# A change to a kernel

A Trainium2 kernel in Tile. Each change is traced through the code before it is run; then its result is given, and at the end why.

## The inputs

From the reference program:

~~~python
D_MODEL = 1024
BATCH = 1
SEQ = 512
DEPTH = 2
WINDOWS = (128, 512, 2048)
DILATIONS = (1, 4, 16)
N_GROUPS = 3
HEADS_PER_GROUP = 8
HEAD_DIM = 128
N_ATTN_HEADS = N_GROUPS * HEADS_PER_GROUP
ATTN_OUT_WIDTH = HEADS_PER_GROUP * HEAD_DIM
QKV_WIDTH = N_GROUPS * 3 * HEADS_PER_GROUP * HEAD_DIM
NUM_BUCKETS = 32
MAX_DISTANCE = 2048
LRU_WIDTH = D_MODEL
LRU_BLOCKS = 4
LRU_BLOCK_WIDTH = LRU_WIDTH // LRU_BLOCKS
LRU_CONV_WIDTH = 4
LRU_C = 8.0
D_FF = 3 * D_MODEL
FFN_CONV_WIDTH = 3
RMS_EPS = 1e-6
NEG_INF = -1e30
N_ATTN_LAYERS = (DEPTH + 1) // 2
N_LRU_LAYERS = DEPTH // 2
kernel_name = "hybrid_dilated_attn_rglru_convffn"
_drawn_inputs = setup_inputs
def setup_inputs(seed: int = 0) -> dict:
    key = jax.random.key(seed)
    ks = jax.random.split(key, 32)
    f32 = jnp.float32
    nrm = lambda k, shape, s: jax.random.normal(k, shape, f32) * s
    gain = lambda k: 1.0 + 0.05 * jax.random.normal(k, (DEPTH, D_MODEL), f32)
    a_target = jax.random.uniform(ks[20], (N_LRU_LAYERS, LRU_WIDTH), f32, 0.9, 0.999)
    p = a_target ** (1.0 / LRU_C)
    lam = jnp.log(p) - jnp.log1p(-p)
    return {
        "x": nrm(ks[0], (BATCH, SEQ, D_MODEL), 1.0),
        "norm_mix_pre": gain(ks[1]),
        "norm_mix_post": gain(ks[2]),
        "norm_ffn_pre": gain(ks[3]),
        "norm_ffn_post": gain(ks[4]),
        "rel_bias": nrm(ks[5], (NUM_BUCKETS, N_ATTN_HEADS), 0.5),
        "attn_w_qkv": nrm(ks[6], (N_ATTN_LAYERS, D_MODEL, QKV_WIDTH), D_MODEL ** -0.5),
        "attn_w_o": nrm(ks[7], (N_ATTN_LAYERS, ATTN_OUT_WIDTH, D_MODEL), ATTN_OUT_WIDTH ** -0.5),
        "lru_w_in": nrm(ks[8], (N_LRU_LAYERS, D_MODEL, 2 * LRU_WIDTH), D_MODEL ** -0.5),
        "lru_conv_w": nrm(ks[9], (N_LRU_LAYERS, LRU_CONV_WIDTH, LRU_WIDTH), LRU_CONV_WIDTH ** -0.5),
        "lru_conv_b": nrm(ks[10], (N_LRU_LAYERS, LRU_WIDTH), 0.02),
        "lru_ga_w": nrm(ks[11], (N_LRU_LAYERS, LRU_BLOCKS, LRU_BLOCK_WIDTH, LRU_BLOCK_WIDTH), LRU_BLOCK_WIDTH ** -0.5),
        "lru_ga_b": nrm(ks[12], (N_LRU_LAYERS, LRU_BLOCKS, LRU_BLOCK_WIDTH), 0.02),
        "lru_gx_w": nrm(ks[13], (N_LRU_LAYERS, LRU_BLOCKS, LRU_BLOCK_WIDTH, LRU_BLOCK_WIDTH), LRU_BLOCK_WIDTH ** -0.5),
        "lru_gx_b": nrm(ks[14], (N_LRU_LAYERS, LRU_BLOCKS, LRU_BLOCK_WIDTH), 0.02),
        "lru_lambda": lam,
        "lru_w_out": nrm(ks[15], (N_LRU_LAYERS, LRU_WIDTH, D_MODEL), LRU_WIDTH ** -0.5),
        "ffn_w_up": nrm(ks[16], (DEPTH, D_MODEL, 2 * D_FF), D_MODEL ** -0.5),
        "ffn_conv_w": nrm(ks[17], (DEPTH, FFN_CONV_WIDTH, 2 * D_FF), FFN_CONV_WIDTH ** -0.5),
        "ffn_conv_b": nrm(ks[18], (DEPTH, 2 * D_FF), 0.02),
        "ffn_w_down": nrm(ks[19], (DEPTH, D_FF, D_MODEL), D_FF ** -0.5),
    }
def setup_inputs(seed=0):
    import zlib
    import numpy as np
    out = dict(_drawn_inputs(seed))
    spreads = {}
    factors = {'lru_ga_b': 28.589, 'lru_gx_b': 8.0}
    for name, (base, spread) in spreads.items():
        noise = np.random.default_rng([zlib.crc32(name.encode()), seed]).standard_normal(out[name].shape)
        drawn = base * np.exp(spread * noise) if base else spread * noise
        out[name] = __import__('jax').numpy.asarray(drawn.astype(out[name].dtype))
    for name, factor in factors.items():
        out[name] = (out[name] * factor).astype(out[name].dtype)
    return out
~~~

## The kernel

This version passes the check below. Parts that the changes do not touch are left out, as marked.

~~~python
import math
from contextlib import ExitStack
import numpy as np
import concourse.bass as bass
import concourse.tile as tile
from concourse import mybir
from concourse.masks import make_identity
from concourse._compat import with_exitstack
F32 = mybir.dt.float32
F32R = mybir.dt.float32r
I32 = mybir.dt.int32
AF = mybir.ActivationFunctionType
ALU = mybir.AluOpType
AX = mybir.AxisListType
P = 128
S = 512
D = 1024
KD = D // P
HEADS = 8
HD = 128
D_FF = 3 * D
EPS = 1e-6
NEG = -1e30
BUCKETS = 32
MAX_DISTANCE = 2048
SCALE = HD**-0.5
TOE = 384
W_UNITS = 8
RAW_BUFS = 2
SLOTS = {"gate": 1, "pair": 2}
CHAINS = {"first": 0, "sum": 0, "first1": 1, "add1": 1, "sum1": 1}
GEN_BUFS = 29
TOE_BUFS = 2
CP_PAD = 8
WARM = 14
PAIRS = [(0, None), (1, None), (3, 2), (5, 4), (7, 6), (9, 8), (10, None), (11, None)]
WIDE_STEPS = (1, 2, 2, 2)
TOKEN_PACE = (1, 1, 1, 1, 1, 1, 1, 1)
SHORT_ORDER = [
    ([0, 1], [0, 1, 2]), ([0], [3]), ([2, 3], [0]), ([1], [3]), ([2, 3], [1]), ([2], [2, 3]), ([3], [2, 3]),
]
LAST_ORDER = [
    ([0, 1], [0, 1, 2]), ([2], [0]), ([0], [3]), ([1], [3]), ([3], [0]), ([2, 3], [1]), ([2], [2, 3]), ([3], [2, 3]),
]
VALUE_STEPS = [("l", 1, 1), ("l", 2, 0), ("l", 2, 1), ("l", 3, 0), ("l", 3, 1), ("s", 0, 0)]
VALUE_STEPS += [("s", 0, 2), ("s", 0, 3), ("s", 1, 0), ("s", 1, 1), ("s", 1, 2), ("s", 1, 3)]
def _bucket(dist):
    max_exact = BUCKETS // 2
    d = np.maximum(dist, 1).astype(np.float64)
    large = max_exact + (
        np.log(d / max_exact) / np.log(MAX_DISTANCE / max_exact) * (BUCKETS - max_exact)
    ).astype(np.int32)
    large = np.minimum(large, BUCKETS - 1)
    return np.where(dist < max_exact, dist, large).astype(np.int32)
# ... lines 55 to 58 left out
    rows = [
        np.where((n0 >= 0) & (n0 <= 128), _bucket(np.clip(n0, 0, 128)), BUCKETS),
        np.where((n1 >= 0) & (n1 <= 127), _bucket(np.clip(n1, 0, 127) * 4), BUCKETS),
        np.where((n1 >= 0) & (n1 <= 127) & (n1 % 4 == 0), _bucket(np.clip(n1, 0, 127) // 4 * 16), BUCKETS),
    ]
# ... lines 64 to 103 left out
):
    nc = tc.nc
    ctx.enter_context(tc.manual_schedule())
    cp = ctx.enter_context(tc.tile_pool(name="cp", bufs=1))
    twice = cp.tile([P, CP_PAD], F32, tag="pad", name="pad")
    htp = ctx.enter_context(tc.tile_pool(name="htp", bufs=1))
    wp = ctx.enter_context(tc.tile_pool(name="wp", bufs=W_UNITS))
    gp = ctx.enter_context(tc.tile_pool(name="gp", bufs=GEN_BUFS))
    sp = ctx.enter_context(tc.tile_pool(name="sp", bufs=8))
    pp = ctx.enter_context(tc.tile_pool(name="pp", bufs=8, space=bass.MemoryType.PSUM))
    dp = ctx.enter_context(tc.tile_pool(name="dp", bufs=1, space=bass.MemoryType.DRAM))
    uid = [0]
    def nm(s):
        uid[0] += 1
        return f"{s}{uid[0]}"
    def gen(dt=F32, s="g"):
        return gp.tile([P, 512], dt, tag="g", name=nm(s))
    def psum(s="ps"):
        return pp.tile([P, 512], F32, tag="ps", name=nm(s))
    def small(cols, s="s"):
        return sp.tile([P, cols], F32, tag=f"s{cols}", name=nm(s))
    mm = nc.tensor.matmul
    ident = cp.tile([P, P], F32, tag="ident", name="ident")
    make_identity(nc, ident)
    xs_sb = []
    def load_x(t, cuts=1, src=None):
        xt = htp.tile([P, D], F32, tag="x", name=nm("x"), bufs=8)
        n = D // cuts
        for i in range(cuts):
            c = slice(i * n, (i + 1) * n)
            nc.sync.dma_start(xt[:, c], (x[0, t * P : (t + 1) * P, :] if src is None else src)[:, c])
        return xt
    def gains(*srcs, eng=nc.gpsimd):
        g = cp.tile([P, 2, D], F32, tag="gain", name=nm("gain"))
        for i, (src, layer) in enumerate(srcs):
            row = src[layer]
            eng.dma_start(g[:, i, :], bass.AP(tensor=row.tensor, offset=row.offset, ap=[[0, P], [1, D]]))
        return [g[:, i, :] for i in range(2)]
    def split(hi, lo, raw):
        nc.scalar.activation(hi, raw, AF.Copy)
        nc.vector.tensor_tensor(lo, raw, hi.bitcast(F32), op=ALU.subtract)
    plan = []
    state = {"dma": 0, "cv": 0, "live": 0, "next": 0, "read": 0, "rows": False, "hold": False, "slots": 4}
    raws, units, pieces = {}, {}, []
    sides, first_tiles = [], []
    total = {"busy": [False, False], "open": True, "sum": None}
    def parts_of(kind, raw):
        if kind == "feat":
            return [raw[:, :, m * P : (m + 1) * P] for m in range(2)]
        if kind in CHAINS and not kind.startswith("sum"):
            return []
        if kind == "duo":
            return [raw[:, 4 * i : 4 * i + 4, :] for i in range(2)]
        if kind == "value" or kind in CHAINS and raw.shape[2] == 512:
            return [raw[:, 2 * i : 2 * i + 2, :] for i in range(2)]
        if kind in SLOTS:
            return raw
        if kind == "rows":
            return [raw[:, i : i + 1, :] for i in range(2)]
        return [raw]
    def pump(limit=2, now=False):
        for _ in range(limit):
            while not pieces and state["cv"] < state["dma"]:
                i = state["cv"]
                pieces.extend((i, j, u) for j, u in enumerate(parts_of(plan[i][0], raws.pop(i))))
                state["cv"] += 1
            if pieces and state["live"] < W_UNITS:
                i, j, raw = pieces.pop(0)
                last = not pieces
                hi, lo = (
                    wp.tile([P] + list(raw.shape[1:]), F32R, tag=t, name=nm("w" + t)) for t in ("hi", "lo")
                )
                if i < 2 or now:
                    low_parts()
                    h = raw.shape[1] // 2
                    cuts = [(slice(None), slice(0, h)), (slice(None), slice(h, 2 * h))]
                    if raw.shape[1] == 1:
                        cuts = [(slice(None), slice(0, 1), slice(n, n + 512)) for n in (0, 512)]
                    for c in cuts:
                        split(hi[c], lo[c], raw[c])
                    if last:
                        done_reading(i)
                else:
                    nc.scalar.activation(hi, raw, AF.Copy)
                    low_parts()
                    late.append((i, j, lo, raw, hi, last))
                units[i, j] = (hi, lo)
                state["live"] += 1
            loads()
    late = []
    def low_parts():
        for i, _, lo, raw, hi, last in late:
            nc.vector.tensor_tensor(lo, raw, hi.bitcast(F32), op=ALU.subtract)
            if last:
                done_reading(i)
        late.clear()
    def done_reading(i):
        kind = plan[i][0]
        if kind in CHAINS:
            total["busy"][CHAINS[kind]] = False
        elif kind in SLOTS:
            state["slots"] += SLOTS[kind]
        else:
            state["read"] += 1
    def loads():
        while state["dma"] < len(plan):
            kind = plan[state["dma"]][0]
            if kind in CHAINS:
                full = total["busy"][CHAINS[kind]] or not total["open"]
            elif kind in SLOTS:
                full = state["slots"] < SLOTS[kind]
            else:
                full = state["dma"] - state["read"] >= RAW_BUFS
            if full:
                break
            load()
    def add_up(i, kind, cols, srcs):
        first, n = kind.startswith("first"), CHAINS[kind]
        if total["sum"] is None:
            total["sum"] = cp.tile([P, 512 // cols, 4, cols], F32, tag="gain", name=nm("sum"))
        part = total["sum"][:, n]
        at = 0
        for src, m in srcs:
            dst = part[:, :, at : at + m]
            if first:
                nc.sync.dma_start(dst, src)
            else:
                nc.gpsimd.dma_start(dst, src, accum_op=ALU.add)
            at += m
        raws[i] = part
        total["busy"][n] = kind.startswith("sum")
        state["read"] += 1
        state["dma"] += 1
    def load():
        i = state["dma"]
        kind, kd, cols, srcs = plan[i]
        if kind in CHAINS:
            return add_up(i, kind, cols, srcs)
        if kind in SLOTS:
            n = SLOTS[kind]
            raw = [htp.tile([P, kd // n, cols], F32, tag="x", name=nm("raw"), bufs=8) for _ in range(n)]
            state["read"] += 1
            state["slots"] -= n
        else:
            raw = wp.tile([P, kd, cols], F32, tag="raw", name=nm("raw"), bufs=RAW_BUFS)
        at = 0
        for src, n in srcs:
            if kind == "pair":
                for k in range(n):
                    nc.sync.dma_start(raw[k], src[:, k : k + 1, :])
            elif kind == "gate":
                nc.sync.dma_start(raw[0][:, at : at + n, :], src)
            elif i < 2:
                for k in (0, 2):
                    nc.sync.dma_start(raw[:, k : k + 2, :], src[:, k : k + 2, :])
            else:
                nc.sync.dma_start(raw[:, :, at : at + n] if kind in ("value", "duo", "one") else raw[:, at : at + n, :], src)
            at += n
        raws[i] = raw
        state["dma"] += 1
    def chunk():
        i = state["next"]
        state["next"] += 1
        return i
    def take(i, j):
        while (i, j) not in units:
            before = state["live"]
            pump(1, True)
            if before == state["live"]:
                low_parts()
                loads()
                pump(1, True)
            assert before != state["live"], (i, j, plan[i][0], state, total["busy"], total["open"])
        if any((i, j) == key[:2] for key in late):
            low_parts()
        return units[i, j]
    def done(n=1):
        state["live"] -= n
    def side(steps, delay=1, late=False):
        sides.append([delay, steps, late])
    def tick():
        run_sides(False)
        if not state["hold"]:
            pump(1 if state["live"] >= W_UNITS - 2 else 2)
        if state["rows"]:
            low_parts()
            loads()
        run_sides(True)
    def run_sides(late):
        for s in list(sides):
            if s[2] != late:
                continue
            s[0] -= 1
            if s[0] <= 0:
                try:
                    s[0] = next(s[1])
                except StopIteration:
                    sides.remove(s)
    def drain():
        while sides:
            tick()
    def w_cols(w, c0):
        plan.append(("feat", KD, 256, [(w[:, c0 : c0 + 256].rearrange("(k p) c -> p k c", p=P), KD)]))
    def w_value(w, *cuts):
        for i in range(2):
            rows = w[i * 512 : (i + 1) * 512, :]
            plan.append(
                ("value", 4, 512, [(rows[:, c0 : c0 + n].rearrange("(k p) c -> p k c", p=P), n) for c0, n in cuts])
            )
    def w_quarter(kind, w, i, cuts):
        rows = w[i * 512 : (i + 1) * 512, :]
        plan.append(
            (kind, 4, 512, [(rows[:, c0 : c0 + n].rearrange("(k p) c -> p k c", p=P), n) for c0, n in cuts])
        )
    def w_rows(w, r0, kind="rows"):
        plan.append((kind, 2, D, [(w[r0 : r0 + 256, :].rearrange("(k p) c -> p k c", p=P), 2)]))
    PASSES = [(0, 0), (0, 1), (1, 0)]
    def mm3(dst, l, r, start, stop):
        for n, (a, b) in enumerate(PASSES):
            mm(dst, l[a], r[b], start=start and n == 0, stop=stop and n == 2)
    def rms(parts, before=None, after=None):
        ss, b, v, y, q = small(2), small(1), small(1), small(1), small(1)
        for i, h in enumerate(parts):
# ... lines 327 to 340 left out
    def root_table():
        one = small(1)
        nc.scalar.activation(one, ident[:, 0:1], AF.Sqrt)
    def halves(ap):
        return [ap[:, 0:512], ap[:, 512:1024]]
    def new_hT():
        return tuple(htp.tile([P, KD, S], F32R, tag=f"hT{i}", name=nm(f"hT{i}")) for i in range(2))
    def prenorm(t, hT, g, wait):
        xh, gh = halves(xs_sb[t]), halves(g)
        xs = [gen(s="xs") for _ in range(2)]
        def gained(i):
            nc.vector.tensor_tensor(xs[i], xh[i], gh[i], op=ALU.mult)
        y, q = rms(xh, lambda: gained(0), lambda: gained(1))
        for i in range(2):
            nc.vector.tensor_scalar(xs[i], xs[i], y, q, op0=ALU.mult, op1=ALU.mult)
        yield wait
        transposed(t, xs, hT)
    def transposed(t, xs, hT, parts=(0, 1)):
        for i in parts:
            ps = psum("tr")
            for k in range(4):
                nc.tensor.transpose(ps[:, k * P : (k + 1) * P], xs[i][:, k * P : (k + 1) * P], ident)
            ps3 = ps.rearrange("p (k c) -> p k c", k=4)
            hi = hT[0][:, 4 * i : 4 * i + 4, t * P : (t + 1) * P]
            lo = hT[1][:, 4 * i : 4 * i + 4, t * P : (t + 1) * P]
            nc.scalar.activation(hi, ps3, AF.Copy)
            nc.vector.tensor_tensor(lo, ps3, hi.bitcast(F32), op=ALU.subtract)
# ... lines 368 to 399 left out
    def postnorm(t, banks, g, final):
        xh, gh = halves(xs_sb[t]), halves(g)
        u = [gen(s="post") for _ in range(2)]
        def gained(i):
            nc.vector.tensor_tensor(u[i], banks[i], gh[i], op=ALU.mult)
        y, q = rms(banks, lambda: gained(0), lambda: gained(1))
        nc.vector.tensor_tensor(y, y, q, op=ALU.mult)
        for i in range(2):
            nc.vector.scalar_tensor_tensor(xh[i], u[i], y, xh[i], op0=ALU.mult, op1=ALU.add)
            if final:
                nc.sync.dma_start(out[0, t * P : (t + 1) * P, i * 512 : (i + 1) * 512], xh[i])
    def norms(t, banks, post_g, pre_g, hT, spill):
        state["hold"] = t >= 2
        postnorm(t, banks, post_g, hT is None)
        if spill:
            nc.sync.dma_start(spill[t], xs_sb[t])
        if hT is not None:
            yield from prenorm(t, hT, pre_g, 3 if t == 3 else 4)
        if t == 3:
            state["hold"] = False
            total["open"] = True
    def feat(W, hT, dst, n0, n1):
        for k in range(KD):
            mm3(
                dst[:, n0:n1],
                [w[:, k, :] for w in W],
                [h[:, k, n0:n1] for h in hT],
                k == 0,
                k == KD - 1,
            )
    def corner(hT, i, j):
        return lambda a: hT[a][:, 4 * i : 4 * i + 4, j * 256 : (j + 1) * 256]
    def token_sums(hT):
        made = {}
        terms_of = {
            3: [((1, 1), 1), ((0, 1), -1)],
            2: [((0, 0), 1)],
            4: [((1, 0), -1)],
            1: [((0, 1), 1), ((0, 0), -1)],
        }
        def make(pace):
            pace = iter(pace)
            prior, rest = None, []
            for name in (3, 2, 4, 1):
                hi, lo = (htp.tile([P, 4, 256], F32R, tag="x", name=nm("T"), bufs=8) for _ in range(2))
                made[name] = hi, lo
                parts = [(corner(hT, *ij)(x).bitcast(F32), sg) for ij, sg in terms_of[name] for x in range(2)]
                if name in (3, 1):
                    first = parts.pop(0)[0]
                    prior = [first[:, 2 * h : 2 * h + 2] for h in range(2)]
                r = [gen(s="run").rearrange("p (k c) -> p k c", k=2) for _ in range(2)]
                for h in range(2):
                    k = slice(2 * h, 2 * h + 2)
                    a = prior[h]
                    for b, sg in parts:
                        nc.vector.tensor_tensor(r[h], a, b[:, k], op=ALU.add if sg > 0 else ALU.subtract)
                        a = r[h]
                    nc.scalar.activation(hi[:, k], r[h], AF.Copy)
                    for f in rest:
                        f()
                    rest = [
                        lambda k=k, a=a, hi=hi, lo=lo: nc.vector.tensor_tensor(
                            lo[:, k], a, hi[:, k].bitcast(F32), op=ALU.subtract
                        )
                    ]
                    yield next(pace)
                prior = r
            rest[0]()
        return (lambda name: lambda a: made[name][a]), make
    def feat_tiles(n, hT, sink, halves=False, between=None):
        if halves:
            ids = [chunk() for _ in range(n)]
            W = {}
            banks = [psum() for _ in range(2 * n)]
            for hf in range(2):
                for j in range(2 * n):
                    if not hf:
                        W[j] = take(ids[j // 2], j % 2)
                    feat(W[j], hT, banks[j], hf * 256, hf * 256 + 256)
                    if hf:
                        done()
                        sink(j, banks[j])
                    tick()
            return
        for c in range(n):
            i = chunk()
            for m in range(2):
                ps = psum()
                feat(take(i, m), hT, ps, 0, S)
                done()
                sink(2 * c + m, ps)
                tick()
                if between:
                    between()
    def rows_proj(nchunks, act, order, post, pre, spill=None):
        A = {}
        seq = []
        for _, cs in order:
            seq += [k for c in cs for k in (2 * c, 2 * c + 1) if k not in seq]
        def prep(n):
            for k in seq[:n]:
                a = None if k in A else act(k)
                if a:
                    A[k] = a
        def run():
            return rows_run(nchunks, A, prep, seq, order, post, pre, spill)
        return prep, run
    def rows_run(nchunks, A, prep, seq, order, post, pre, spill):
        total.update(open=False, sum=None)
        post_g, pre_g = gains(*[g for g in (post, pre) if g is not None])
        hT = new_hT() if pre is not None else None
        W, banks = {}, {}
        left = {}
# ... lines 513 to 515 left out
        for tiles, chunks in order:
# ... lines 517 to 549 left out
        return hT
    def act_split(srcs):
        def f(k):
            if isinstance(srcs, dict) and k not in srcs:
                return None
            hi, lo = gen(F32R, "ahi"), gen(F32R, "alo")
            split(hi, lo, srcs[k])
            return hi, lo
        return f
    def columns(parts):
        n = sum(c for _, c in parts)
        st = gen(s="st")
        at = 0
        for src, c in parts:
            nc.sync.dma_start(st[at : at + c, :P], src)
            at += c
        ps = psum("cols")
        nc.tensor.transpose(ps[:, :n], st[:n, :P], ident[:n, :n])
        res = cp.tile([P, n], F32, tag=f"cols{n}", name=nm("cols"), bufs=4 if n == 96 else 1)
        nc.vector.tensor_copy(res, ps[:, :n])
        return res
    ffn_cols, lru_cols = {}, []
    def feature_columns():
# ... lines 573 to 580 left out
        c8 = cp.tile([P, 8], F32, tag="c8", name="c8")
# ... lines 582 to 597 left out
        for layer in range(2):
# ... lines 599 to 603 left out
    def ffn(layer, hT, post, pre, spill):
        ca, cc = ffn_cols[layer]
        def conv(ps, j):
            u = gen(s="u")
            nc.scalar.activation(
                u, ps, AF.Identity, scale=cc[:, j : j + 1], bias=cc[:, 48 + j : 49 + j]
            )
            for d, wc in ((1, ca[:, 48 + j : 49 + j]), (2, ca[:, j : j + 1])):
                nc.vector.scalar_tensor_tensor(
                    u[:, d:], ps[:, : S - d], wc, u[:, d:], op0=ALU.mult, op1=ALU.add
                )
            return u
        gv = {}
        def gated(b, ps, j):
            m = b % 2
            if b < 2:
                u = conv(ps, 2 * j + m)
                nc.scalar.activation(u, u, AF.Gelu_apprx_tanh)
                gv[2 * j + m] = u
            else:
                u = conv(ps, 24 + 2 * j + m)
                nc.vector.tensor_tensor(gv[2 * j + m], gv[2 * j + m], u, op=ALU.mult)
        total_of, make = token_sums(hT)
        def sevenths(j):
            outs = {}
            def product(piece, act, *then):
                W = take(*piece)
                q = psum("vq")
                for n in range(2):
                    for k in range(4):
                        mm3(
                            q[:, n * 256 : (n + 1) * 256],
                            [w[:, k, n * P : (n + 1) * P] for w in W],
                            [act(a)[:, k, :] for a in range(2)],
                            k == 0,
                            k == 3,
                        )
                done()
                return q
            def out(p, s, a, q, op):
                if p not in outs:
                    outs[p] = [gen(s="w") for _ in range(2)]
                for n in range(2):
                    c = slice(n * 256, (n + 1) * 256)
                    nc.vector.tensor_tensor(outs[p][n][:, s * 256 : (s + 1) * 256], a[:, c], q[:, c], op=op)
            tt, add, sub = nc.vector.tensor_tensor, ALU.add, ALU.subtract
            c, y = gen(s="c"), gen(s="y")
            duo = chunk()
            q = product((duo, 0), corner(hT, 0, 0))
            nc.scalar.activation(c, q, AF.Copy)
            yield
            chunk()
            q = product((chunk(), 0), total_of(3))
            tt(y, c, q, op=add)
            yield
            q = product((duo, 1), corner(hT, 1, 0))
            out(0, 0, c, q, add)
            yield
            chunk()
            chunk()
            q = product((chunk(), 0), total_of(2))
            tt(y, q, y, op=sub)
            tt(c, q, c, op=sub)
            yield
            q = product((chunk(), 0), total_of(4))
            out(1, 0, y, q, sub)
            yield
            q = product((chunk(), 0), corner(hT, 1, 1))
            tt(c, q, c, op=sub)
            yield
            chunk()
            q = product((chunk(), 0), total_of(1))
            out(1, 1, y, q, add)
            out(0, 1, c, q, sub)
            def ends():
                for p in range(2):
                    for n in range(2):
                        gated(2 * n + p, outs[p][n], j)
                        yield 3
            side(ends())
        order = [([0, 1, 2, 3], range(9)), ([0], range(9, 12)), ([1], range(9, 12))]
        order += [([2, 3], [9]), ([2], [10, 11]), ([3], [10, 11])]
        prep, run = rows_proj(12, act_split(gv), order, post, pre)
        for j, wide in PAIRS:
            if j == 11:
                prep(3)
            if j == 1:
                side(make(TOKEN_PACE))
            steps = sevenths(wide) if wide else None
            at = iter(WIDE_STEPS if wide else (0, 0, 0, 0))
            def sink(b, ps):
                gated(b, ps, j)
            def between():
                for _ in range(next(at)):
                    next(steps, None)
                    tick()
            feat_tiles(2, hT, sink, j == 0, between)
        for t in range(4):
            xs_sb[t] = load_x(t, src=spill[t])
        return run()
    def attention(hT, post, pre, spill):
        e_sb = gen(s="e")
        back = cp.tile([P, P], F32, tag="back", name="back")
        res2 = cp.tile([P, 8], F32, tag="res", name="res")
        res, block = res2[:, 0:4], res2[:, 4:8]
        rowv = [dp.tile([8, TOE], F32, name=f"rowv{g}") for g in range(3)]
        skew = [dp.tile([8, P, TOE], F32, name=f"skew{g}") for g in range(3)]
        def biases():
            rb = cp.tile([BUCKETS + 1, 24], F32, tag="rb", name="rb")
# ... lines 713 to 734 left out
        def toeplitz(dst, g, h, n):
            o = skew[g].offset + h * P * TOE + 127
            nc.gpsimd.dma_start(dst, bass.AP(tensor=skew[g].tensor, offset=o, ap=[[TOE - 1, P], [1, n]]))
        vrows = {}
        st0 = cp.tile([P, 4, 2, 8], F32, tag="st0", name="st0")
        o0 = []
        def qk(ps, scale, permute):
            o = gen(s="qk")
            dst = o.rearrange("p (r u) -> p r u", r=4) if permute else o
            src = ps.rearrange("p (u r) -> p r u", r=4) if permute else ps
            if scale is not None:
                nc.scalar.activation(dst, src, AF.Copy, scale=scale)
            else:
                nc.vector.tensor_copy(dst, src)
            return o
        def values(vs):
# ... lines 751 to 753 left out
            for t in range(4):
# ... lines 755 to 757 left out
                for u in range(4):
                    W = take(ids[u // 2], u % 2)
# ... lines 760 to 781 left out
        def product(banks, act):
            i = chunk()
            for j in range(2):
                W = take(i, j)
                for u in range(2):
                    for k in range(2):
                        for n, (a, b) in enumerate(PASSES):
                            mm(
                                banks[u],
                                act(a)[:, 2 * j + k, u * P : (u + 1) * P],
                                W[b][:, k, :],
                                start=(j, k, n) == (0, 0, 0),
                                stop=(j, k, n) == (1, 1, 2),
                            )
                done()
        def value_steps(p0):
            vds = [dp.tile([S, 512], F32, name=f"vrows{p0 + i}") for i in range(2)]
            vrows.update({p0: vds[0], p0 + 1: vds[1]})
            def two():
                return [psum("vq") for _ in range(2)]
            def out(p, s, tiles):
                for u in range(2):
                    t = 2 * s + u
                    nc.sync.dma_start(vds[p][t * P : (t + 1) * P, :], tiles[u])
            def each(dst, a, b, op):
                for u in range(2):
                    nc.vector.tensor_tensor(dst[u], a[u], b[u], op=op)
            def steps():
                q = two()
                c = [gen(s="c") for _ in range(2)]
# ... lines 812 to 850 left out
        def by_residue(vd, vs):
            for r in range(4):
                o = gen(s="vp")
                nc.sync.dma_start(o, vd.rearrange("(u r) c -> r u c", r=4)[r])
                vs.append(o)
        def qk_sink(q, k, permute):
            def f(b, ps):
                (q if b % 4 < 2 else k).append(qk(ps, SCALE if b % 4 < 2 else None, permute))
            return f
        def vtile(vs, t, part):
            return vs[t][:, part * P : (part + 1) * P]
        def scores(dst, ps, bias, mx):
            nc.vector.tensor_tensor_reduce(
                dst, ps, bias, scale=1.0, scalar=3 * NEG, op0=ALU.add, op1=ALU.max, accum_out=mx
            )
        def local(h, hh, q, k, v):
            T = gp.tile([P, 256], F32, tag="toe", name=nm("toe"), bufs=TOE_BUFS)
            toeplitz(T, 0, h, 256)
            L = [gen(s="L") for _ in range(2)]
# ... lines 870 to 912 left out
            od = dp.tile([P, 512], F32, name=f"o0d{h}")
            nc.sync.dma_start(od, o)
            o0.append(od)
        def strided(h, hh, qks, v, ahead=None):
# ... lines 917 to 921 left out
            def exps(L, neg, gi):
                for r in range(4):
                    c = slice(r * P, (r + 1) * P)
                    nc.scalar.activation(
                        L[:, c], L[:, c], AF.Exp, bias=neg[:, r : r + 1],
                        accum_out=s12[:, 4 * gi + r : 4 * gi + r + 1],
                    )
            for gi in range(2):
                q, k = qks[gi]
                T = gp.tile([P, 256], F32, tag="toe", name=nm("toe"), bufs=TOE_BUFS)
# ... lines 932 to 936 left out
                L = gen(s="L")
# ... lines 938 to 1013 left out
        def regroup():
# ... lines 1015 to 1025 left out
            st1 = cp.tile([P, 2, 8, 4], F32, tag="st1", name="st1")
            nc.vector.tensor_copy(st1.rearrange("p s h r -> p (s h r)"), pst[:, :64])
            st1_box.append(st1)
        total_of, make = token_sums(hT)
        build = biases()
        next(build)
        def one(g):
            yield next(g)
        def value_all():
            side(make([1] * 8), late=True)
            yield
            yield from value_steps(0)
            yield from value_steps(2)
        steps = value_all()
        def step(*at):
            if at in VALUE_STEPS:
                next(steps, None)
                tick()
# ... lines 1044 to 1060 left out
        prep, run = rows_proj(4, act_split(oT), LAST_ORDER, post, pre, spill)
# ... lines 1062 to 1091 left out
    def lru(hT, post, pre, spill):
        cl, c8 = lru_cols
        xb, xs = [], []
        def conv(ps, j):
            u = gen(s="xb")
            nc.scalar.activation(u, ps, AF.Identity, scale=cl[:, 24 + j : 25 + j], bias=cl[:, 32 + j : 33 + j])
            for d in (1, 2, 3):
                wc = cl[:, (3 - d) * 8 + j : (3 - d) * 8 + j + 1]
                nc.vector.scalar_tensor_tensor(
                    u[:, d:], ps[:, : S - d], wc, u[:, d:], op0=ALU.mult, op1=ALU.add
                )
            hi, lo = gen(F32R, "xhi"), gen(F32R, "xlo")
            split(hi, lo, u)
            xb.append(u)
            xs.append((hi, lo))
        hs, rs, gb = [], {}, []
        def gates(n):
            W = take(chunk(), 0)
# ... lines 1110 to 1150 left out
        def gate(j):
            if j < len(hs) and j < len(gb):
                nc.vector.tensor_tensor(hs[j], hs[j], gb[j], op=ALU.mult)
        def gate_out(j2):
            def f(m, ps):
                u = gen(s="gb")
                nc.scalar.activation(u, ps, AF.Gelu_apprx_tanh)
                gb.append(u)
                gate(len(gb) - 1)
            feat_tiles(1, hT, f)
# ... lines 1161 to 1169 left out
        prep, run = rows_proj(4, act_split(hs), SHORT_ORDER, post, pre, spill)
# ... lines 1171 to 1176 left out
    def quarters(p0):
        def q(kind, i, f):
            return kind, qkv, i, [(g * 3 * D + 2 * D + (p0 + f) * 256, 256) for g in (1, 2)]
        return [
            [q("value", 0, 0), q("value", 1, 0)],
            [q("first", 0, 0), q("sum", 0, 1)],
            [q("sum", 1, 1)],
            [q("sum", 1, 0)],
            [q("value", 1, 1)],
            [q("first", 0, 1), q("sum", 1, 1)],
        ]
    parts = iter(quarters(0) + quarters(2))
    def value_part(*at):
        if at in VALUE_STEPS:
            for q in next(parts):
                w_quarter(*q)
    def quarters_of(w, j, part):
        def q(kind, i, f, rows=512):
            srcs = [w[i * 512 : i * 512 + rows, g * D_FF + j * 256 + f * P :][:, :P] for g in range(2)]
            plan.append((kind, rows // P, 256, [(r.rearrange("(k p) c -> p k c", p=P), P) for r in srcs]))
        if part == 0:
            q("duo", 0, 0, 1024)
            q("first", 0, 0)
            q("sum", 0, 1)
            return
        q("first1", 0, 0)
        q("add1", 0, 1)
        q("sum1", 1, 1)
        q("one", 1, 1)
        q("sum1", 1, 0)
        q("first", 0, 1)
        q("sum", 1, 1)
    for hp in range(4):
        if hp % 2 == 0:
            w_value(qkv, (2 * D + hp * 256, 512))
        for j in range(2):
            w_cols(qkv, j * D + hp * 256)
            value_part("l", hp, j)
    for hp in range(4):
        for c, (g, j) in enumerate(((1, 0), (1, 1), (2, 0), (2, 1))):
            w_cols(qkv, g * 3 * D + j * D + hp * 256)
            value_part("s", hp, c)
    for c in range(4):
        w_rows(attn_w_o[0], c * 256)
    for layer in range(2):
        if layer:
            lru_parts = [("x", 0), ("x", 1), ("x", 2), ("g", 0), ("x", 3), ("g", 1), ("g", 2), ("g", 3)]
            for kind, n in lru_parts + [("b", n) for n in range(4)]:
                if kind == "g":
                    plan.append(("gate", 4, 256, [(w[0, n].rearrange("(k p) c -> p k c", p=P), 2) for w in (lru_ga_w, lru_gx_w)]))
                else:
                    w_cols(w_in, n * 256 + (D if kind == "b" else 0))
            for c in range(4):
                w_rows(lru_w_out[0], c * 256, "pair")
        for j, wide in PAIRS:
            w_cols(ffn_w_up[layer], j * 256)
            if wide:
                quarters_of(ffn_w_up[layer], wide, 0)
            w_cols(ffn_w_up[layer], D_FF + j * 256)
            if wide:
                quarters_of(ffn_w_up[layer], wide, 1)
        for c in range(12):
            w_rows(ffn_w_down[layer], c * 256)
    def warm_up():
        one, ps = gen(F32R, "one"), psum("warm")
        nc.vector.memset(one.bitcast(F32), 1.0)
        for _ in range(WARM):
            mm(ps, one[:, :P], one, start=True, stop=True)
    hT = new_hT()
    warm_up()
    root_table()
    xs_sb.append(load_x(0, 2))
    g = gains((norm_mix_pre, 0), eng=nc.sync)[0]
    load()
    for t in range(1, 4):
# ... lines 1252 to 1274 left out
    spills = [[dp.tile([P, D], F32, name=f"xd{i}{t}") for t in range(4)] for i in range(2)]
    hT = attention(hT, (norm_mix_post, 0), (norm_ffn_pre, 0), spills[0])
    hT = ffn(0, hT, (norm_ffn_post, 0), (norm_mix_pre, 1), spills[0])
    hT = lru(hT, (norm_mix_post, 1), (norm_ffn_pre, 1), spills[1])
    ffn(1, hT, (norm_ffn_post, 1), None, spills[1])
    drain()
_INS = [
# ... lines 1282 to 1285 left out
def kernel(**inputs):
# ... lines 1287 to 1294 left out
    for name, value in [(n, inputs[n]) for n in _INS] + list(consts.items()):
        a = _np.ascontiguousarray(value)
        arrays[f"in_{name}_dram"] = a
        args.append(nc.dram_tensor(f"in_{name}_dram", a.shape, _mybir.dt.from_np(a.dtype), kind="ExternalInput").ap())
    args.append(nc.dram_tensor("out_0_dram", (1, S, D), _mybir.dt.float32, kind="ExternalOutput").ap())
# ... lines 1300 to 1304 left out
~~~

## The check

Each version is built for the chip and then run in the instruction-level simulator with its race detector on. The run must end, and the outputs must be finite and agree with the reference within bounds. A version can fail by a data race, a semaphore race, a deadlock, NaN or inf, wrong values, a read of memory that it has not written, or a refusal by the build. The simulator fills memory that was never written with NaN and refuses most reads of bytes that still belong to an earlier tile. Tile gives a tile its slot at its first write; tiles of one tag take their slots in the order in which the code first writes them, while other ready work may be reordered; a deadlock over slots is found when the kernel is built.

## Change 1, to the kernel above

~~~diff
--- before.py
+++ after.py
@@ -28,12 +28,11 @@
 W_UNITS = 8
 RAW_BUFS = 2
 SLOTS = {"gate": 1, "pair": 2}
-CHAINS = {"first": 0, "sum": 0, "first1": 1, "add1": 1, "sum1": 1}
 GEN_BUFS = 29
 TOE_BUFS = 2
 CP_PAD = 8
 WARM = 14
-PAIRS = [(0, None), (1, None), (3, 2), (5, 4), (7, 6), (9, 8), (10, None), (11, None)]
+PAIRS = [([0, 1], False), ([2, 3], True), ([4, 5], True), ([6, 7], True), ([8, 9], True), ([10, 11], False)]
 WIDE_STEPS = (1, 2, 2, 2)
 TOKEN_PACE = (1, 1, 1, 1, 1, 1, 1, 1)
 SHORT_ORDER = [
@@ -146,15 +145,23 @@
     state = {"dma": 0, "cv": 0, "live": 0, "next": 0, "read": 0, "rows": False, "hold": False, "slots": 4}
     raws, units, pieces = {}, {}, []
     sides, first_tiles = [], []
-    total = {"busy": [False, False], "open": True, "sum": None}
+    total = {"open": True, "sum": None}
+    finished, after = set(), {}
     def parts_of(kind, raw):
         if kind == "feat":
             return [raw[:, :, m * P : (m + 1) * P] for m in range(2)]
-        if kind in CHAINS and not kind.startswith("sum"):
+        if kind == "first":
             return []
-        if kind == "duo":
-            return [raw[:, 4 * i : 4 * i + 4, :] for i in range(2)]
-        if kind == "value" or kind in CHAINS and raw.shape[2] == 512:
+        if kind == "left":
+            total["left"] = raw
+            return [raw[:, 0:4, :]]
+        if kind == "right":
+            low_parts()
+            left, both = total["left"], sum_tile(256)
+            nc.vector.tensor_tensor(both[:, 0], left[:, 0:4, :], raw[:, 0:4, :], op=ALU.add)
+            nc.vector.tensor_tensor(both[:, 1], raw[:, 0:4, :], raw[:, 4:8, :], op=ALU.add)
+            return [both[:, 0], left[:, 4:8, :], raw[:, 4:8, :]]
+        if kind == "value" or kind == "sum" and raw.shape[2] == 512:
             return [raw[:, 2 * i : 2 * i + 2, :] for i in range(2)]
         if kind in SLOTS:
             return raw
@@ -181,6 +188,7 @@
                         cuts = [(slice(None), slice(0, 1), slice(n, n + 512)) for n in (0, 512)]
                     for c in cuts:
                         split(hi[c], lo[c], raw[c])
+                    finished.add((i, j))
                     if last:
                         done_reading(i)
                 else:
@@ -192,24 +200,23 @@
             loads()
     late = []
     def low_parts():
-        for i, _, lo, raw, hi, last in late:
+        for i, j, lo, raw, hi, last in late:
+            finished.add((i, j))
             nc.vector.tensor_tensor(lo, raw, hi.bitcast(F32), op=ALU.subtract)
             if last:
                 done_reading(i)
         late.clear()
     def done_reading(i):
         kind = plan[i][0]
-        if kind in CHAINS:
-            total["busy"][CHAINS[kind]] = False
-        elif kind in SLOTS:
+        if kind in SLOTS:
             state["slots"] += SLOTS[kind]
-        else:
-            state["read"] += 1
+        elif kind not in ("left", "sum", "kept"):
+            state["read"] += 1 + (kind == "right")
     def loads():
         while state["dma"] < len(plan):
             kind = plan[state["dma"]][0]
-            if kind in CHAINS:
-                full = total["busy"][CHAINS[kind]] or not total["open"]
+            if kind in ("first", "sum", "kept"):
+                full = after.get(state["dma"], None) not in finished or not total["open"]
             elif kind in SLOTS:
                 full = state["slots"] < SLOTS[kind]
             else:
@@ -217,27 +224,27 @@
             if full:
                 break
             load()
-    def add_up(i, kind, cols, srcs):
-        first, n = kind.startswith("first"), CHAINS[kind]
+    def sum_tile(cols):
         if total["sum"] is None:
             total["sum"] = cp.tile([P, 512 // cols, 4, cols], F32, tag="gain", name=nm("sum"))
-        part = total["sum"][:, n]
+        return total["sum"]
+    def add_up(i, kind, cols, srcs):
+        part = sum_tile(cols)[:, int(kind == "kept")]
         at = 0
         for src, m in srcs:
             dst = part[:, :, at : at + m]
-            if first:
+            if kind == "first":
                 nc.sync.dma_start(dst, src)
             else:
                 nc.gpsimd.dma_start(dst, src, accum_op=ALU.add)
             at += m
         raws[i] = part
-        total["busy"][n] = kind.startswith("sum")
         state["read"] += 1
         state["dma"] += 1
     def load():
         i = state["dma"]
         kind, kd, cols, srcs = plan[i]
-        if kind in CHAINS:
+        if kind in ("first", "sum", "kept"):
             return add_up(i, kind, cols, srcs)
         if kind in SLOTS:
             n = SLOTS[kind]
@@ -257,7 +264,7 @@
                 for k in (0, 2):
                     nc.sync.dma_start(raw[:, k : k + 2, :], src[:, k : k + 2, :])
             else:
-                nc.sync.dma_start(raw[:, :, at : at + n] if kind in ("value", "duo", "one") else raw[:, at : at + n, :], src)
+                nc.sync.dma_start(raw[:, :, at : at + n] if kind == "value" else raw[:, at : at + n, :], src)
             at += n
         raws[i] = raw
         state["dma"] += 1
@@ -273,7 +280,7 @@
                 low_parts()
                 loads()
                 pump(1, True)
-            assert before != state["live"], (i, j, plan[i][0], state, total["busy"], total["open"])
+            assert before != state["live"], (i, j, plan[i][0], state, total["open"])
         if any((i, j) == key[:2] for key in late):
             low_parts()
         return units[i, j]
@@ -302,8 +309,11 @@
     def drain():
         while sides:
             tick()
-    def w_cols(w, c0):
-        plan.append(("feat", KD, 256, [(w[:, c0 : c0 + 256].rearrange("(k p) c -> p k c", p=P), KD)]))
+    def w_added(w, r0, c0, behind):
+        plan.append(("sum", 4, 256, [(w[r0 : r0 + 512, c0 : c0 + 256].rearrange("(k p) c -> p k c", p=P), 256)]))
+        after[len(plan) - 1] = behind
+    def w_cols(w, c0, kind="feat"):
+        plan.append((kind, KD, 256, [(w[:, c0 : c0 + 256].rearrange("(k p) c -> p k c", p=P), KD)]))
     def w_value(w, *cuts):
         for i in range(2):
             rows = w[i * 512 : (i + 1) * 512, :]
@@ -614,15 +624,14 @@
                 )
             return u
         gv = {}
-        def gated(b, ps, j):
-            m = b % 2
+        def gated(b, ps, k):
+            u = conv(ps, k if b < 2 else 24 + k)
             if b < 2:
-                u = conv(ps, 2 * j + m)
                 nc.scalar.activation(u, u, AF.Gelu_apprx_tanh)
-                gv[2 * j + m] = u
+            if k in gv:
+                nc.vector.tensor_tensor(gv[k], gv[k], u, op=ALU.mult)
             else:
-                u = conv(ps, 24 + 2 * j + m)
-                nc.vector.tensor_tensor(gv[2 * j + m], gv[2 * j + m], u, op=ALU.mult)
+                gv[k] = u
         total_of, make = token_sums(hT)
         def sevenths(j):
             outs = {}
@@ -648,56 +657,53 @@
                     nc.vector.tensor_tensor(outs[p][n][:, s * 256 : (s + 1) * 256], a[:, c], q[:, c], op=op)
             tt, add, sub = nc.vector.tensor_tensor, ALU.add, ALU.subtract
             c, y = gen(s="c"), gen(s="y")
-            duo = chunk()
-            q = product((duo, 0), corner(hT, 0, 0))
+            left, right = chunk(), chunk()
+            q = product((left, 0), corner(hT, 0, 0))
             nc.scalar.activation(c, q, AF.Copy)
             yield
-            chunk()
-            q = product((chunk(), 0), total_of(3))
+            q = product((right, 0), total_of(3))
             tt(y, c, q, op=add)
             yield
-            q = product((duo, 1), corner(hT, 1, 0))
+            q = product((right, 1), corner(hT, 1, 0))
             out(0, 0, c, q, add)
             yield
-            chunk()
-            chunk()
             q = product((chunk(), 0), total_of(2))
             tt(y, q, y, op=sub)
             tt(c, q, c, op=sub)
             yield
-            q = product((chunk(), 0), total_of(4))
+            q = product((right, 2), total_of(4))
             out(1, 0, y, q, sub)
             yield
             q = product((chunk(), 0), corner(hT, 1, 1))
             tt(c, q, c, op=sub)
             yield
-            chunk()
             q = product((chunk(), 0), total_of(1))
             out(1, 1, y, q, add)
             out(0, 1, c, q, sub)
             def ends():
                 for p in range(2):
                     for n in range(2):
-                        gated(2 * n + p, outs[p][n], j)
+                        gated(0, outs[p][n], 2 * (j + p) + n)
                         yield 3
             side(ends())
         order = [([0, 1, 2, 3], range(9)), ([0], range(9, 12)), ([1], range(9, 12))]
         order += [([2, 3], [9]), ([2], [10, 11]), ([3], [10, 11])]
         prep, run = rows_proj(12, act_split(gv), order, post, pre)
-        for j, wide in PAIRS:
-            if j == 11:
-                prep(3)
-            if j == 1:
-                side(make(TOKEN_PACE))
-            steps = sevenths(wide) if wide else None
-            at = iter(WIDE_STEPS if wide else (0, 0, 0, 0))
-            def sink(b, ps):
-                gated(b, ps, j)
+        for js, wide in PAIRS:
+            steps = sevenths(js[0]) if wide else None
+            at = iter(WIDE_STEPS if wide else (0,) * 16)
             def between():
                 for _ in range(next(at)):
                     next(steps, None)
                     tick()
-            feat_tiles(2, hT, sink, j == 0, between)
+            for j in js:
+                if j == 11:
+                    prep(3)
+                if j == 1:
+                    side(make(TOKEN_PACE))
+                def sink(b, ps):
+                    gated(2 if wide else b, ps, 2 * j + b % 2)
+                feat_tiles(1 if wide else 2, hT, sink, j == 0, between)
         for t in range(4):
             xs_sb[t] = load_x(t, src=spill[t])
         return run()
@@ -1186,26 +1192,17 @@
             [q("first", 0, 1), q("sum", 1, 1)],
         ]
     parts = iter(quarters(0) + quarters(2))
+    finished.add(None)
+    chain = []
     def value_part(*at):
         if at in VALUE_STEPS:
             for q in next(parts):
+                if q[0] in ("first", "sum"):
+                    if chain:
+                        after[len(plan)] = chain[-1]
+                    if q[0] == "sum":
+                        chain.append((len(plan), 1))
                 w_quarter(*q)
-    def quarters_of(w, j, part):
-        def q(kind, i, f, rows=512):
-            srcs = [w[i * 512 : i * 512 + rows, g * D_FF + j * 256 + f * P :][:, :P] for g in range(2)]
-            plan.append((kind, rows // P, 256, [(r.rearrange("(k p) c -> p k c", p=P), P) for r in srcs]))
-        if part == 0:
-            q("duo", 0, 0, 1024)
-            q("first", 0, 0)
-            q("sum", 0, 1)
-            return
-        q("first1", 0, 0)
-        q("add1", 0, 1)
-        q("sum1", 1, 1)
-        q("one", 1, 1)
-        q("sum1", 1, 0)
-        q("first", 0, 1)
-        q("sum", 1, 1)
     for hp in range(4):
         if hp % 2 == 0:
             w_value(qkv, (2 * D + hp * 256, 512))
@@ -1228,13 +1225,22 @@
                     w_cols(w_in, n * 256 + (D if kind == "b" else 0))
             for c in range(4):
                 w_rows(lru_w_out[0], c * 256, "pair")
-        for j, wide in PAIRS:
-            w_cols(ffn_w_up[layer], j * 256)
-            if wide:
-                quarters_of(ffn_w_up[layer], wide, 0)
-            w_cols(ffn_w_up[layer], D_FF + j * 256)
-            if wide:
-                quarters_of(ffn_w_up[layer], wide, 1)
+        w_up = ffn_w_up[layer]
+        for js, wide in PAIRS:
+            if not wide:
+                for j in js:
+                    w_cols(w_up, j * 256)
+                    w_cols(w_up, D_FF + j * 256)
+                continue
+            a, b = (j * 256 for j in js)
+            w_cols(w_up, D_FF + a)
+            w_cols(w_up, a, "left")
+            w_cols(w_up, b, "right")
+            w_cols(w_up, D_FF + b)
+            w_added(w_up, 512, b, (len(plan) - 2, 0))
+            w_added(w_up, 512, a, (len(plan) - 1, 0))
+            plan.append(("kept", 4, 256, []))
+            after[len(plan) - 1] = (len(plan) - 5, 0)
         for c in range(12):
             w_rows(ffn_w_down[layer], c * 256)
     def warm_up():
~~~

### Trace

1. Hunks in order.
- Constants: `CHAINS` goes; `PAIRS` becomes lists of two column blocks with a flag.
- `parts_of`: new kinds "left" and "right"; "right" adds two VectorE sums into `both`, the tag "gain" tile `[P, 2, 4, 256]`.
- `pump`, `low_parts`: record converted pieces in `finished`.
- `done_reading`, `loads`: `state["read"]` counting; chain loads gated by `after`.
- `sum_tile`, `add_up`, `load`: half `int(kind == "kept")` of the sum tile.
- `take`: assert text. `w_added`, `w_cols`: new plan entries.
- `gated`, `sevenths`, the `PAIRS` loop: new chunk order and indices; tags "g", "ps".
- `value_part`: `after` for the attention chain. Plan for `ffn_w_up`.
`rows_run`, `value_steps` and `steps` are partly left out.

2. Plan against `chunk()`. A wide pair appends F_a=n, L=n+1, R=n+2, F_b=n+3, S1=n+4, S2=n+5, K=n+6. `after`: S1 gets `len(plan) - 2` evaluated at length n+4, so (R,0); S2 gets (n+4,0)=S1; K at length n+7 gets (n+2,0)=(R,0). Consumption: `feat_tiles(1, ...)` for js[0] takes n; the first `between` (1 step) takes L and R; the second (2 steps) uses (R,0), (R,1). js[1] takes n+3; the third `between` takes n+4, then (R,2); the fourth takes n+5, n+6. Seven steps match `WIDE_STEPS` (1,2,2,2). Non-wide pairs call `between` eight times against sixteen zeros. The order agrees.

3. Algebra. Let A, B be the upper and lower 512 rows of block a, C, D those of b; x0=corner(0,0), x1=corner(1,0), y0=corner(0,1), y1=corner(1,1). `token_sums` gives T3=y1−y0, T2=T3+x0, T4=T2−x1, T1=y0−x0. Weights: (L,0)=A, (R,0)=A+C, (R,1)=B, (R,2)=D, S1=A+C+D, S2=A+C+D+B, K=`both[:, 1]`=C+D.
- c=A·x0; y=c+(A+C)T3; out(0,0)=A·x0+B·x1.
- q4=(A+C+D)T2; y=q4−y = −A·x0+(A+C+D)x0+D·T3 = C·x0+D·T2; out(1,0)=y−D·T4 = C·x0+D·x1.
- c=q4−A·x0; then c=S2·y1−c. out(1,1)=y+(C+D)T1 = C·y0+D(T2+T1) = C·y0+D·y1.
- out(0,1)=c−(C+D)T1. With s=A+C+D: s·y1+B·y1−s(y1−y0+x0)+A·x0−(C+D)(y0−x0) = B·y1+A·y0.
All four quarters are right. `outs[p][n]` is gate tile `2 * (j + p) + n`: 4..7 for j=2, 16..19 for j=8. The plain tiles use `24 + k`, column `D_FF + 128k`. `gated` multiplies in either arrival order. For non-wide, b=0,1 give gate tiles 2j, 2j+1 and b=2,3 the matching values.

4. Can S1 accumulate before (R,0) is read? `finished.add((i, j))` in `low_parts` precedes the `lo` instruction by one line, with no `loads()` between, so the DMA is traced after both reads and Tile orders it by the tile's access history. The destination `part[:, :, 0:256]` is `[P,4,256]`, like the source, on `nc.gpsimd` as accumulation requires. S2 waits for (S1,0). K has no sources and reads `both[:, 1]`, written in `parts_of("right")`.

5. Can the next pair's `both` writes overtake S2 or K? `pump` calls `parts_of` only `while not pieces`, in plan order, so K's `hi` is traced first; the `low_parts()` in the conversion of the next pair's F_a flushes K's pending `lo` before `both[:, 1]` is overwritten. S2's `lo` was flushed by K's conversion.

6. Raw slots, `RAW_BUFS` = 2. Outstanding = `dma − read`. L holds a slot until R's last piece, where `read` rises by 2. With F_a and L out, R loads after F_a's `done_reading`; with L and R out, F_b is held until (R,2)'s `lo` is traced. S1, S2, K raise `dma` and `read` together. A new raw tile is therefore first written only after the last reader of its slot is traced. R needs L and itself: exactly two slots.

7. Does `take` stall on `W_UNITS` = 8? Conversion order: F_a0, F_a1, L0, R0, R1, R2, F_b0, F_b1, S1, S2, K. Consumption swaps only R2 behind F_b0 and S1. When S1 is wanted, R2 and F_b1 are live, 2 of 8. S1 loads after F_b, which needs R2's `lo`: a later `pump`/`low_parts` supplies it; the fallback `low_parts(); loads(); pump(1, True)` covers the pending case, also for S2 behind S1's late piece. For the first wide pair, prefetch reaches (R,0) through at most eight live units.

8. `sum_tile` inside "right" ignores `total["open"]`. Can it claim the single "gain" slot while `post_g`, `pre_g` are still to be read? `rows_run` resets `total.update(open=False, sum=None)`. The first R of a layer lies behind four feat chunks (8 pieces), F_a (2) and L (1). Units cap at 8 live, and R's load needs F_a read, hence F_a converted, hence `done()` calls inside `ffn`, after `run()` has returned `hT`. The last `prenorm` reads `pre_g` before its `yield`; whether that side is traced by then lies in the unseen lines, but `feat` reads all of `hT` first, which needs it. The old sum tile is never pending at `rows_run`: chunks 10 and 11 lie between. Shape `[P,2,4,256]` is 8 KiB, equal to the gain tile.

9. Attention chain. Entries per half: value, value | first, sum | sum | sum | value | first, sum. The first "first" has no `after`, and `None` is in `finished` before any `loads()`. Its "sum" has an empty chain too; the two DMAs on one tile are ordered by Tile, write before accumulate. Later ones wait for (previous sum, 1), the last of its two parts `raw[:, 2i:2i+2, :]`. The second "first" and its "sum" share one condition and load in plan order. With cols=512 the tile is `[P,1,4,512]`, index 0. This reproduces the old busy flag.

10. Operand legality. The new `tensor_tensor` ops read two fp32 SBUF operands from partition 0 and write fp32 SBUF. Neighbours are the `lo` subtractions, under Tile's waits. The float32r `hi`/`lo` come from the same `split` path, shape `[P,4,256]`, 4 KiB as for feat pieces.

11. Tag "g", `GEN_BUFS` = 29, at the last wide pair (8, 9). Before it `gv` holds 16 tiles (0..15) once `ends` finishes. The pair adds value tiles 16..19 (4), `c`, `y` (2), `outs` (4): 26. At `ends`, `c` and `y` are released; each `conv` takes one transient `u`: 16+4+4+1 = 25. In the old code the pair (9,8) held 16, two gate tiles, transient `u`, `c`, `y`, four `outs`: about 25. The leftover `ends` of the previous pair (12 ticks) overlaps early, when fewer tiles exist: 16 + up to 4 old `outs` + 1 + new 2..3 + `c`, `y` + 2 `outs`, about 27 at most. During pair (10, 11): 20 + 4 `outs` draining + gates 2 + transients, about 27. At `prep(3)`, j=11: 22 + 6 = 28, as before, provided `ends` has finished; 4 ticks at j=10 plus prior ticks leave some `outs` pending, as in the old schedule, where j=10 also followed the last `side(ends())`. There tiles 16,17 were created by `ends`; here they already exist, and each split releases its `gv` source. The count is close but stays within 29.

12. Weighing. Algebra, chunk order, raw slots and sum-tile ordering close. The remaining exposure is slot pressure on tag "g", which would show as a build deadlock. The riskiest new access is the overwrite of `both[:, 1]`, closed by `low_parts()` in the conversion of the next pair's F_a. The version is expected to pass.

Verdict before the run: it passes the check (chance of passing: 72 in 100).

### Result

The version deadlocked.

~~~text
DeadlockException: Deadlock detected!
Tile gain1593_8808 (needed by I-8809, InstDMACopy from kernel.py::139) is waiting for a slot of tag 'gain' of pool 'cp' (bufs=1); all of that tag's slots are held by gain1235_6817.
Tile raw1221_6737 (needed by I-6738, InstDMACopy from kernel.py::267) is waiting for a slot of tag 'raw' of pool 'wp' (bufs=2); all of that tag's slots are held by raw1195_6573, raw1205_6649.
Tile u1218_6727 (needed by I-6728, InstActivation from kernel.py::618) is waiting for a slot of tag 'g' of pool 'gp' (bufs=29); all of that tag's slots are held by ahi1206_6651, ahi1208_6655, ahi1210_6659, alo1207_6652, alo1209_6656, alo1211_6660, u1015_5234, u1031_5348, u1036_5405, u1046_5505, u1065_5620, u1082_5740, u1087_5797, u1097_5897, u1116_6012, u1133_6132, u1138_6189, u1148_6289, u1167_6404, u1188_6530, u1192_6564, u1213_6688, u1217_6722, u961_4832, u975_4947, u984_5016, u997_5125, w1160_6367, w1161_6368.
Tile acc1245_6848 (needed by I-6850, InstMatmult from kernel.py::333) is waiting for a slot of tag 'ps' of pool 'pp' (bufs=8); all of that tag's slots are held by acc1239_6824, acc1240_6825, acc1241_6832, acc1242_6833, acc1243_6840, acc1244_6841, ps1222_6739, ps1226_6773.
If the tiles on a line above must be live at the same time, raise bufs= for their tag or give some of them another tag.
  line 1306, in kernel: with _tile.TileContext(nc) as tc:
~~~

## Trying a fix

The line for `u1218` is the root: tag `g` has 29 slots, held by six `ahi`/`alo` from `prep(3)`, 21 `u` and `w1160`, `w1161`. After `prep(3)` those `u` are products 3 to 19 (17) and the four tiles 20 to 23 of blocks 10 and 11. The last `side(ends())` fires at ticks 0, 3, 6, 9; block 10 supplies ticks 1 to 4, so tick 6 follows block 11's second gate. Its `conv` asks for slot 30, and only its own progress frees the `w` tiles. The old code also reached 29 there, but its new tile was product 17 itself; `gated(0, outs[p][n], 2 * (j + p) + n)` finds all products allocated and adds a temporary. The `raw`, `ps` and `gain` lines follow from the stalled work. A repair must drain `outs` before `prep(3)`; pacing does so without more memory.

~~~diff
--- before.py
+++ after.py
@@ -685,5 +685,5 @@
                     for n in range(2):
                         gated(0, outs[p][n], 2 * (j + p) + n)
-                        yield 3
+                        yield 1
             side(ends())
         order = [([0, 1, 2, 3], range(9)), ([0], range(9, 12)), ([1], range(9, 12))]
~~~

The four gates now fire at ticks 0 to 3, all before `prep(3)`. Tick 0 needs 20 products, four `outs` and one temporary, 25. Block 11 peaks at 17 + 4 + 6 + 1 = 28 of 29. Products 18 and 19 are also complete before the down projection can split them. Earlier pairs only release `outs` sooner. What remains is demand inside the partly unseen `rows_run`, which now starts with no `w` tile pending, and anything in the second layer that this deadlock hid. Chance of passing: 86 in 100.

The patched version passed the check.

The run confirms that draining `outs` sooner closes the fault; the patched version was not run on a chip. It cures it at the source and gives up the wider spacing of the `ends` work in every wide pair. "A repair must drain `outs` before `prep(3)`" is too strong: `yield 2` puts the last call at tick 6 and counts 17 + 4 + 6 + 1 + 1 = 29, which fits. That the `raw`, `ps` and `gain` waits follow is likely, as it rests partly on left-out lines.

## Why change 1 failed

The check's description and the message give the deciding rule: a tile takes a slot of its tag at its first write, the tiles of a tag do so in the order of the code, and a tile waits while all slots are held. A holder keeps its slot until its last use. The original kernel, with the same `yield 3`, was protected because the tile that `ends` created there stayed as a product instead of being an extra temporary, so the count ended exactly at `GEN_BUFS`.

On a chip. The build stops while the instructions are being ordered, so no program exists and nothing reaches a chip.

The trace in hindsight. Step 11 reached the place and closed it on an estimate: "The count is close but stays within 29." It wrote "22 + 6 = 28, as before, provided `ends` has finished", then admitted "some `outs` pending" without counting them, and leaned on "as in the old schedule". It noted that tiles 16 and 17 "already exist" but never added that difference.

The count stopped at `prep(3)`. Just after it 19+6+2 = 27 are live; the two gate tiles of j=11 and the transient are still to come. Counting ticks in `feat_tiles` (one per tile, `between` adding none for non-wide pairs) against `yield 3` would have placed the third `gated` call there. "Prior ticks" is a single tick, and the last call comes nine ticks after the first. The step's "about 27 at most" for the overlap in pair (8, 9) is low as well. At tick 9 of the earlier `ends`, 16 products, four value tiles, `c`, `y`, four new `outs`, one old one and the transient make 28, which fits. Step 11's "about 27" for pair (10, 11) covered only the two gate tiles of j=10.

Step 7's "swaps only R2" was also false, without effect: L0 is consumed before F_a1, and S1 before F_b1. Step 2's eight calls of `between` hold for pair (10, 11) only: block 0 takes the `halves` branch, which never calls it, so pair (0, 1) makes four. That has no effect either. Step 12 named pressure on "g" as the remaining exposure, yet forecast a pass. The patched version passed, so no second fault showed.

To carry over. When a change alters which tiles of a tag are created first while pending work, such as a paced side generator, still holds others, list the live tiles tick by tick through the phase's last loop trip, transients included, for old and new code, and compare the exact peak with `bufs`.
